# A change to a kernel

A Trainium2 kernel in raw Bass. Each change is traced through the code before it is run; then its result is given, and at the end why.

## The inputs

From the reference program:

~~~python
D_MODEL = 1024
BATCH = 1
SEQ = 256
DEPTH = 2
DEC_BATCH = 8
DEC_SEQ = 1
PAST_LEN = 2048
PAGE_SIZE = 128
D_MIX = D_MODEL
D_CONV = D_MIX // 2
D_LRU = D_MIX - D_CONV
N_LRU_HEADS = 8
LRU_HEAD_DIM = D_LRU // N_LRU_HEADS
SHORT_CONV_W = 3
LRU_CONV_W = 4
LRU_C = 8.0
D_IN = 3 * D_CONV + 2 * D_LRU
N_MEM = 256
N_MEM_HEADS = 4
MEM_HEAD_DIM = D_MODEL // N_MEM_HEADS
D_FF = 2816
N_EXPERTS = 8
TOP_K = 2
D_FF_EXPERT = 1408
N_DENSE = (DEPTH + 1) // 2
N_MOE = DEPTH // 2
EPS = 1e-6
kernel_name = 'hybrid_shortconv_rglru_xattn_moe_step'
~~~

The reference program's inputs, by name, type and shape:

~~~text
x_prompt: float32 [1, 256, 1024]
x_sample: float32 [8, 1, 1024]
state_shortconv: float32 [2, 8, 2, 512]
state_lru_conv: float32 [2, 8, 3, 512]
state_lru_h: float32 [2, 8, 512]
cache_mem_k: float32 [2, 8, 256, 4, 256]
cache_mem_v: float32 [2, 8, 256, 4, 256]
mem_prompt: float32 [1, 256, 1024]
norm_mix: float32 [2, 1024]
w_in: float32 [2, 1024, 2560]
w_short_conv: float32 [2, 3, 512]
w_lru_conv: float32 [2, 4, 512]
b_lru_conv: float32 [2, 512]
w_lru_a: float32 [2, 8, 64, 64]
b_lru_a: float32 [2, 512]
w_lru_x: float32 [2, 8, 64, 64]
b_lru_x: float32 [2, 512]
lru_lambda: float32 [2, 512]
norm_conv_out: float32 [2, 512]
norm_lru_out: float32 [2, 512]
w_mix_out: float32 [2, 1024, 1024]
norm_xattn: float32 [2, 1024]
norm_mem: float32 [2, 1024]
w_q: float32 [2, 1024, 1024]
w_k: float32 [2, 1024, 1024]
w_v: float32 [2, 1024, 1024]
w_o: float32 [2, 1024, 1024]
norm_ffn: float32 [2, 1024]
w_ff_gate: float32 [1, 1024, 2816]
w_ff_up: float32 [1, 1024, 2816]
w_ff_down: float32 [1, 2816, 1024]
w_router: float32 [1, 1024, 8]
w_moe_gate: float32 [1, 8, 1024, 1408]
w_moe_up: float32 [1, 8, 1024, 1408]
w_moe_down: float32 [1, 8, 1408, 1024]
norm_final: float32 [1024]
~~~

## The kernel

This version passes the check below. Parts that the changes do not touch are left out, as marked.

~~~python
import concourse.bass as bass
from concourse import mybir
from contextlib import ExitStack
import numpy as np
D = 1024
KT = D // 128
SEQ, DEC = 256, 8
T = SEQ + DEC
DEPTH = 2
G = 4
NZ = 20
MEM = 256
# ... lines 13 to 15 left out
E, FE = 8, 1408
FET = FE // 128
EPS = 1e-6
AREA = 20800
# ... lines 20 to 22 left out
GQ, DQ = 352, 256
TT = ((0, 128), (128, 128), (256, 8))
PAIR_CHUNKS = 24
# ... lines 26 to 31 stand in the diff
LAYER0 = (0, LAYER_CHUNKS + FFN_CHUNKS)
GU0, DOWN0 = LAYER_CHUNKS, LAYER_CHUNKS + 22
MOE0 = LAYER0[1] + LAYER_CHUNKS
# ... lines 35 to 46 left out
PK = {}
_at = 0
for _k, _n in _w.items():
    PK[_k] = _at
# ... lines 51 to 54 left out
def build(nc, x_in, mem_in, pk_in, dense_in, gu_in, down_in, moe_in, lru_in, router_in, cache_in,
# ... lines 56 to 58 left out
    ALU, ACT, AX = mybir.AluOpType, mybir.ActivationFunctionType, mybir.AxisListType
    ctx = ExitStack()
    with ctx:
        def sb(name, shape, dt=f32):
            return ctx.enter_context(nc.sbuf_tensor(name, shape, dt))
        def sem(name):
            return ctx.enter_context(nc.semaphore(name))
# ... lines 66 to 69 left out
        a_hi = sb("a_hi", [128, KT, T], f32r)
        a_lo = sb("a_lo", [128, KT, T], f32r)
        pk = sb("pk", [128, DEPTH, NPK])
        ones = sb("ones", [128, 128])
        ident = sb("ident", [128, 128])
        epsb = sb("epsb", [128, 1])
        warm = sb("warm", [128, 1])
        sml = sb("sml", [128, G, NOC])
        nsp = sb("nsp", [128, DEPTH, 2, G])
        spt = sb("spt", [128, 4, DEPTH, G])
        rt = sb("rt", [128, T])
        rstd = sb("rstd", [128, T])
# ... lines 82 to 84 left out
        base = probe - AREA * 4
        def at(name, offset, shape, dt=f32):
            size = int(np.prod(shape[1:])) * (2 if dt == bf16 else 4)
            assert offset + size <= AREA * 4, name
            return nc.alloc_sbuf_tensor_at(name, shape, dt, offset=base + offset)
# ... lines 90 to 99 left out
        sq = at("sq", 40960, [128, KT, T])
# ... lines 101 to 103 left out
        hf = at("hf", 71040, [128, KT, T])
# ... lines 105 to 111 left out
        o_s = at("o_s", 75008, [128, D])
        h_hi = at("h_hi", 24576, [128, FFT, T], f32r)
# ... lines 114 to 121 stand in the diff
        xg_lo = at("xg_lo", 32768, [128, KT, 256], f32r)
        oh = at("oh", 40960, [128, 3, 256], f32r)
        oht = at("oht", 44032, [128, 2, T], f32r)
        sgm = at("sgm", 46144, [128, 2, GQ])
        hm = at("hm", 48960, [128, FE])
        hx_hi, hx_lo = ([at(f"{nm}{e}", 54592 + 5632 * (2 * e + part), [128, FET, 128], f32r) for e in range(2)]
                        for part, nm in enumerate(("hx_hi", "hx_lo")))
        lg = at("lg", 32768, [128, T])
        rw = at("rw", 33824, [128, KT, E])
        iot_i = at("iot_i", 34080, [128, 128], i32)
        lt = at("lt", 34592, [128, 3, E])
        top = at("top", 34688, [128, 3, 8])
        topi = at("topi", 34784, [128, 3, 8], u32)
        topf = at("topf", 34880, [128, 3, 8])
        m1 = at("m1", 80576, [128, 3, E])
        m2 = at("m2", 80672, [128, 3, E])
        msk = at("msk", 35168, [128, 3, E], bf16)
        gt = at("gt", 80768, [128, 3, 4])
        tri = at("tri", 35296, [128, 128], bf16)
# ... lines 141 to 146 stand in the diff
        cnt_i = at("cnt_i", 80512, [128, 8], i32)
        gs = at("gs", 80544, [128, 2])
        ps = ctx.enter_context(nc.psum_tensor("ps", [128, 8, 512], f32))
        raw_full = [sem(f"raw_full{i}") for i in range(RAWS)]
        spare_full = [sem(f"spare_full{i}") for i in range(2)]
        hi_done, lo_done, pe_done, evac = sem("hi_done"), sem("lo_done"), sem("pe_done"), sem("evac")
# ... lines 153 to 155 left out
        consts, dve_c = sem("consts"), sem("dve_chain")
        n_sq, n_ss, n_rt, n_h, n_hi, n_lo = (sem(n) for n in (
            "norm_squares", "norm_sum", "norm_root", "norm_scaled", "norm_hi", "norm_lo"))
# ... lines 159 to 167 left out
        comb_ready, sp_ready = sem("combine_weights"), sem("softplus_ready")
        n_fold, pool_c, iu_done, sc_done = (sem(n) for n in (
            "norm_squares_folded", "pool_chain", "lru_gated_input", "short_conv_done"))
        cache_used, zeros, cx_done = sem("cache_used"), sem("masks_zeroed"), sem("short_conv_input")
        silu_done, ff_h = sem("silu_done"), sem("ff_h_ready")
        tk_mm, tk_cp, wr_ready, lg_mm, lg_cp, lt_mm, rk_in, rk_mm, route = (sem(n) for n in (
            "tok_major_mm", "tok_major_copied", "router_split", "logits_mm", "logits_copied", "logits_t_mm",
# ... lines 175 to 182 stand in the diff
        class Chain:
            def __init__(self, eng, s):
                self.eng, self.sem, self.n, self.off = eng, s, 0, 0
            def __call__(self, ins):
                ins.then_inc(self.sem, 1)
# ... lines 188 to 194 stand in the diff
            return buf[:, 4 * e + q, 0:DQ]
# ... lines 196 to 209 stand in the diff
        @block.sync
        def _(sp):
# ... lines 212 to 269 left out
            for j in range(2):
                sp.wait_ge(n_h, nh_of("fin", 4 * j + 4))
                sp.dma_start(y_out[:, 4 * j:4 * j + 4], hf[:, 4 * j:4 * j + 4]).then_inc(s_y, 16)
            sp.wait_ge(s_y, 32)
        @block.gpsimd
        def _(pool):
            fold_chain = Chain(pool, pool_c)
            def fold(name, buf):
                for j in range(3):
                    pool.wait_ge(n_sq, sq_of(name, j + 1))
                    fold_chain(pool.tensor_tensor(buf[:, 2 * j], buf[:, 2 * j], buf[:, 2 * j + 1], ALU.add))
                    fold_chain.wait()
                    if j:
                        ins = pool.tensor_tensor(buf[:, 0], buf[:, 0], buf[:, 2 * j], ALU.add)
                        if j == 1:
                            fold_chain(ins)
                        else:
                            ins.then_inc(n_fold, 1)
            def fold_group(name, buf):
                pool.wait_ge(n_sq, sq_of(name, 1))
                fold_chain(pool.tensor_tensor(buf[:, 0:2], buf[:, 0:2], buf[:, 2:4], ALU.add))
                fold_chain.wait()
                pool.tensor_tensor(buf[:, 0], buf[:, 0], buf[:, 1], ALU.add).then_inc(n_fold, 1)
            pool.memset(ones[:], 1.0).then_inc(consts, 1)
            pool.memset(ident[:], 0.0).then_inc(consts, 1)
# ... lines 295 to 298 left out
            for l in range(DEPTH):
# ... lines 300 to 327 left out
                if l == DEPTH - 1:
# ... lines 329 to 332 left out
                    pool.memset(wr_hi[:].bitcast(f32), 0.0).then_inc(consts, 1)
                    pool.memset(wr_lo[:].bitcast(f32), 0.0).then_inc(consts, 1)
# ... lines 335 to 345 stand in the diff
                if l == 0:
                    fold("mix1", sq_d)
        @block.scalar
        def _(act):
            def hi(off, k, s):
# ... lines 351 to 357 left out
            def step(off, k, body=None, first=False):
                if not first:
                    hi(off, k + 2, 0)
                if body:
                    body()
                if first:
                    hi(off, k + 2, 0)
                hi(off, k + 2, 1)
            def load_table(function):
                act.activation(warm[:], epsb[:], function)
            def square(dst, src):
                act.activation(dst, src, ACT.Square).then_inc(n_sq, 1)
            def root(name, scale):
                w = MEM if name == "mem" else T
                act.wait_ge(n_ss, order[name] + 1)
                act.activation(rt[:, 0:w], ps[:, 4, 0:w], ACT.Sqrt, bias=epsb[:, 0:1], scale=scale).then_inc(n_rt, 1)
            def norm_hi(name, src, dst, ks=range(0, KT, 2)):
                for k in ks:
                    act.wait_ge(n_h, nh_of(name, k + 2))
                    act.activation(dst[:, k:k + 2], src(k), ACT.Copy).then_inc(n_hi, 1)
            def of(buf):
                return lambda k: buf[:, k:k + 2]
            def x_square(k, j, buf):
                def body():
                    act.wait_ge(evac, k + 1)
                    square(buf[:, 2 * j:2 * j + 2], x[:, 2 * j:2 * j + 2])
                return body
# ... lines 385 to 402 left out
            for l in range(DEPTH):
# ... lines 404 to 409 left out
                    def body():
                        for t in (t0, t0 + 1):
                            act.wait_ge(gates_mm, G * l + t + 1)
                            act.activation(rg[:, t], ps[:, 4 + 2 * (t % 2), 0:T], ACT.Sigmoid,
                                           bias=P[:, PK["b_a"] + t:PK["b_a"] + t + 1]).then_inc(gates_act, 1)
                            act.activation(ig[:, t], ps[:, 5 + 2 * (t % 2), 0:T], ACT.Sigmoid,
                                           bias=P[:, PK["b_x"] + t:PK["b_x"] + t + 1]).then_inc(gates_act, 1)
# ... lines 417 to 480 left out
                for g in range(2):
                    act.activation(a_hi[:, :, SEQ + 4 * g:SEQ + 4 * g + 4], sample_out(g), ACT.Copy).then_inc(at_hi, 1)
# ... lines 483 to 498 stand in the diff
                        def body():
                            act.wait_ge(pe_done, off * 2 + (2 * k + 2))
                            act.wait_ge(evac, off + (k - 1))
                            act.activation(sg[k % 2][:], ps[:, 2 * (k % 2), 0:T], ACT.Silu).then_inc(silu_done, 1)
                        return body
                    with act.Fori(0, 5) as i:
                        for u in range(RAWS):
                            step(i * RAWS, GU0 + u, silu(i * RAWS, GU0 + u))
                    for k in range(GU0 + 20, GU0 + 22):
# ... lines 508 to 529 stand in the diff
                with act.Fori(0, 4) as p:
                    it = r * 4 + p
# ... lines 532 to 538 left out
                    for e in range(2):
                        for q in range(4):
                            k = MOE0 + 8 * e + 2 * q
# ... lines 542 to 548 stand in the diff
                            step(off, k + 1)
                    for e in range(2):
                        for q in range(4):
# ... lines 552 to 559 stand in the diff
                                    hidden_hi(1)
# ... lines 561 to 569 left out
        def _(dve):
            chain = Chain(dve, dve_c)
            def col(l, name, i):
                c = PK[name] + i
                return pk[:, l, c:c + 1]
            def lo(off, k, s):
                c, w = halves(k)[s]
                m = 2 * k + s
                dve.wait_ge(hi_done, off * 2 + (m + 1))
                dve.tensor_tensor(wlo[m % 4][:, 0:w], raw[:, k % RAWS, c:c + w], whi[m % 4][:, 0:w].bitcast(f32),
                                  ALU.subtract).then_inc(lo_done, 1)
# ... lines 581 to 665 left out
            for l in range(DEPTH):
# ... lines 667 to 839 left out
                for g in range(2):
                    c = SEQ + 4 * g
                    dve.tensor_tensor(a_lo[:, :, c:c + 4], sample_out(g), a_hi[:, :, c:c + 4].bitcast(f32),
                                      ALU.subtract).then_inc(at_lo, 1)
# ... lines 844 to 854 stand in the diff
                        chain.wait()
# ... lines 856 to 861 stand in the diff
                    dve.wait_ge(s_kv, 32)
                    dve.wait_ge(n_lo, pair_of("m1", 4))
# ... lines 864 to 884 left out
                    for j in range(8):
                        k = DOWN0 + j
                        step(0, k, lambda: dve.tensor_tensor(x[:, j, :], x[:, j, :], ps[:, 2 * (k % 2), 0:T], ALU.add))
            dve.wait_ge(scat_add, 1)
            dve.wait_ge(lg_mm, 1)
# ... lines 890 to 896 stand in the diff
                chain(dve.max(top[:, i], lt[:, i]))
# ... lines 898 to 904 stand in the diff
            numbers = iot[:, 0:E].unsqueeze(1).to_broadcast([128, 3, E])
            for c, m in ((0, m1), (1, m2)):
                chain(dve.tensor_tensor(m[:], numbers, topf[:, :, c:c + 1].to_broadcast([128, 3, E]), ALU.is_equal))
            chain.wait()
            for m in (m1, m2):
# ... lines 910 to 915 stand in the diff
            chain.wait()
            chain(dve.tensor_reduce(cnt[:, 0:1], ps[:, 3, 0:E], AX.X, ALU.max))
# ... lines 918 to 921 left out
            def one_hots(n):
# ... lines 923 to 926 left out
                                                ALU.is_equal)
# ... lines 928 to 942 stand in the diff
            chain(dve.reciprocal(gt[:, :, 3], gt[:, :, 2]))
# ... lines 944 to 946 left out
            chain(dve.tensor_tensor(m1[:], m1[:], gt[:, :, 3:4].to_broadcast([128, 3, E]), ALU.mult))
# ... lines 948 to 955 stand in the diff
                with dve.Fori(0, 4) as p:
                    it = r * 4 + p
                    off = r * 96 + p * 24
                    def hidden_lo(e):
                        for b in range(3):
                            w = 512 if b < 2 else 384
                            dve.wait_ge(hx_h, it * 6 + (3 * e + b + 1))
                            dve.tensor_tensor(hx_lo[e][:, 4 * b:4 * b + w // 128].rearrange("p a c -> p (a c)"),
# ... lines 964 to 969 stand in the diff
                            dve.tensor_tensor(x[:, f], x[:, f], ps[:, 4 + f % 4, 0:T], ALU.add).then_inc(scat_add, 1)
# ... lines 971 to 993 stand in the diff
                    for e in range(2):
# ... lines 995 to 1010 left out
        def _(pe):
            def mm3(out, w_hi, w_lo, m_hi_, m_lo_, first, last):
                pe.matmul(out, w_hi, m_hi_, start=first, stop=False)
                pe.matmul(out, w_hi, m_lo_, start=False, stop=False)
                return pe.matmul(out, w_lo, m_hi_, start=False, stop=last)
# ... lines 1016 to 1031 left out
                def body(k, s):
                    for i in range(KT):
                        if beside and s == 0 and i == 4:
                            beside()
                        last = slab(k, s, i, m_h, m_l, w)
                    return last
# ... lines 1038 to 1075 left out
            def folded_sum(name, src):
                pe.wait_ge(n_fold, FOLDED.index(name) + 1)
                pe.wait_ge(n_rt, order[name])
                pe.matmul(ps[:, 4, 0:T], ones[:], src[:, 0], start=True, stop=False)
                pe.wait_ge(n_sq, sq_of(name, 4))
                pe.matmul(ps[:, 4, 0:T], ones[:], src[:, 6], start=False, stop=False)
                pe.matmul(ps[:, 4, 0:T], ones[:], src[:, 7], start=False, stop=True).then_inc(n_ss, 1)
            def group_sum(name, src):
# ... lines 1084 to 1089 stand in the diff
            for l in range(DEPTH):
# ... lines 1091 to 1100 left out
                    def body(k, s):
                        if s == 1:
                            fn()
                        return values(k, s)
# ... lines 1105 to 1222 left out
                pe.wait_ge(at_lo, 6 * l + 6)
# ... lines 1224 to 1289 stand in the diff
            with pe.Fori(0, rounds) as r:
                with pe.Fori(0, 4) as p:
                    it = r * 4 + p
                    off = r * 96 + p * 24
# ... lines 1294 to 1305 stand in the diff
                        return last
# ... lines 1307 to 1326 left out
                    def scatter(f0, f1):
                        for f in range(f0, f1):
# ... lines 1329 to 1333 left out
                            for e in range(2):
                                for part, y in enumerate((a_hi, a_lo)):
# ... lines 1336 to 1360 stand in the diff
                        pe.wait_ge(hx_l, it * 6 + (3 * e + 3))
                        for c in range(4):
# ... lines 1363 to 1365 left out
                            if 2 <= 4 * e + c < 6:
                                if 4 * e + c == 2:
# ... lines 1368 to 1374 stand in the diff
            for j in range(4):
# ... lines 1376 to 1420 left out
    ins = dict(x_in=x_in, mem_in=mem_in, pk_in=np.stack(packs, axis=1), dense_in=np.stack(layers), gu_in=gu,
               down_in=down, moe_in=moe, lru_in=lru, router_in=router, cache_in=np.concatenate([kc, vc], axis=1))
# ... lines 1423 to 1425 left out
    ins = {f"{k}_dram": c(v) for k, v in ins.items()}
# ... lines 1427 to 1440 left out
~~~

## The check

Each version is built for the chip and then run in the instruction-level simulator with its race detector on. The run must end, and the outputs must be finite and agree with the reference within bounds. A version can fail by a data race, a semaphore race, a deadlock, NaN or inf, wrong values, a read of memory that it has not written, or a refusal by the build. The simulator fills memory that was never written with NaN and refuses most reads of bytes that still belong to an earlier tile.

## Change 1, to the kernel above

~~~diff
--- before.py
+++ after.py
@@ -26,6 +26,7 @@
 CACHES = 16
 RING_CACHES = 12
 HW = 1536
+SEL = 128 + 2 * 8 + 2
 K_A, IN, V, K_B, MIX, K_C, Q, O = 0, 2, 12, 16, 17, 21, 22, 26
 LAYER_CHUNKS = 30
 FFN_CHUNKS = 30
@@ -114,8 +115,11 @@
         h_lo = at("h_lo", 47808, [128, FFT, T], f32r)
         sg = [at(f"sg{i}", 71040 + 1056 * i, [128, T]) for i in range(2)]
         hff = [at(f"hff{i}", 73152 + 1056 * i, [128, T]) for i in range(2)]
-        ht_hi = at("ht_hi", 0, [128, 3, D], f32r)
-        ht_lo = at("ht_lo", 12288, [128, 3, D], f32r)
+        xb = at("xb", 49408, [128, 2, KT, T], f32r)
+        xb_hi, xb_lo = xb[:, 0], xb[:, 1]
+        ht = at("ht", 0, [128, 2, 2, D], f32r)
+        hts = at("hts", 16384, [128, D], f32r)
+        sel = at("sel", 20480, [128, 3, SEL], f32r)
         wr_hi = at("wr_hi", 24576, [128, KT, 128], f32r)
         wr_lo = at("wr_lo", 28672, [128, KT, 128], f32r)
         xg_hi = at("xg_hi", 24576, [128, KT, 256], f32r)
@@ -141,6 +145,11 @@
         one_b = at("one_b", 35552, [128, 128], bf16)
         cnt = at("cnt", 80832, [128, 8])
         valid = at("valid", 35840, [128, 3, E])
+        one_8 = at("one_8", 35936, [128, 128], bf16)
+        tri_8 = at("tri_8", 36192, [128, 128], bf16)
+        rtk = at("rtk", 80864, [128, 3])
+        rsk = at("rsk", 80896, [128, 3])
+        rs = at("rs", 80928, [128, 2])
         iot = at("iot", 79488, [128, 128])
         comb = at("comb", 80000, [128, 3, E + 2])
         rk = at("rk", 80128, [128, 3, 4, E])
@@ -175,8 +184,10 @@
             "rank_in", "rank_mm", "routed"))
         g_in, g_exp, sp_in, sp_exp, ya_done, gs_cp = (sem(n) for n in (
             "gate_diff", "gate_exp", "softplus_in", "softplus_exp", "ya_ready", "slot_gate_ready"))
-        oh_ready, ga_mm, ga_hi, ga_lo, oht_mm, oht_cp, gs_mm = (sem(n) for n in (
-            "onehot_ready", "gather_mm", "gather_hi", "gather_lo", "onehot_t_mm", "onehot_t_ready", "slot_gate_mm"))
+        oh_ready, ga_mm, ga_hi, ga_lo, oht_mm, oht_cp = (sem(n) for n in (
+            "onehot_ready", "gather_mm", "gather_hi", "gather_lo", "onehot_t_mm", "onehot_t_ready"))
+        xb_h, xb_l, tok_ss, tok_rt, sel_id = (sem(n) for n in (
+            "ffn_in_hi", "ffn_in_lo", "token_sums", "token_roots", "slot_select_ident"))
         m_silu, hx_mm, hx_h, hx_l, y_h, scat_mm, scat_add = (sem(n) for n in (
             "moe_silu", "moe_ht_mm", "moe_ht_hi", "moe_ht_lo", "moe_y_hi", "scatter_mm",
             "scatter_added"))
@@ -188,7 +199,8 @@
                 self.n += 1
             def wait(self):
                 self.eng.wait_ge(self.sem, self.n + self.off)
-        NORMS = ["mem", "mix0", "co0", "lo0", "xattn0", "ffn0", "mix1", "co1", "lo1", "xattn1", "ffn1", "fin"]
+        SQUARED = ["mem", "mix0", "co0", "lo0", "xattn0", "ffn0", "mix1", "co1", "lo1", "xattn1", "ffn1", "fin"]
+        NORMS = [name for name in SQUARED if name != "ffn1"]
         order = {name: i for i, name in enumerate(NORMS)}
         FOLDED = ["co0", "lo0", "xattn0", "ffn0", "mix1", "co1", "lo1", "xattn1", "ffn1"]
         def y_part(buf, e, q):
@@ -196,14 +208,14 @@
         def sample_out(g):
             return ps[:, 0:2, :].rearrange("p a (k c) -> p (a k) c", c=128)[:, :, 4 * g:4 * g + 100:33]
         block = ctx.enter_context(nc.Block())
-        SPLITS = ["m0", "mix0", "g0", "xattn0", "ffn0", "m1", "mix1", "g1", "xattn1", "ffn1", "fin"]
+        SPLITS = ["m0", "mix0", "g0", "xattn0", "ffn0", "m1", "mix1", "g1", "xattn1", "fin"]
         def nh_of(name, k):
             return KT * SPLITS.index(name) + k
         def pair_of(name, k):
             return 4 * SPLITS.index(name) + k
         def sq_of(name, k):
             n = 0
-            for q in NORMS:
+            for q in SQUARED:
                 if q == name:
                     return n + k
                 n += 1 if q[:2] in ("co", "lo") else 4
@@ -335,11 +347,17 @@
                     pool.iota(iot_i[:], pattern=[[1, 128]], base=0, channel_multiplier=0).then_inc(consts, 1)
                     pool.memset(one_b[:], 1.0).then_inc(consts, 1)
                     pool.memset(valid[:], 1.0).then_inc(consts, 1)
-                    pool.memset(ht_hi[:, 2].bitcast(f32), 0.0).then_inc(consts, 1)
-                    pool.memset(ht_lo[:, 2].bitcast(f32), 0.0).then_inc(consts, 1)
+                    pool.memset(hts[:].bitcast(f32), 0.0).then_inc(consts, 1)
+                    pool.memset(sel[:].bitcast(f32), 0.0).then_inc(consts, 1)
                     pool.wait_ge(consts, 11)
-                    pool.affine_select(out=valid[:, 2], in_=valid[:, 2], compare_op=ALU.is_gt, fill=0.0, base=DEC,
+                    pool.affine_select(out=valid[:, 2], in_=valid[:, 2], compare_op=ALU.is_gt, fill=0.0, base=2 * DEC,
                                        pattern=[[0, E]], channel_multiplier=-1).then_inc(consts, 1)
+                    pool.affine_select(out=one_8[:], in_=one_b[:], compare_op=ALU.is_gt, fill=0.0, base=DEC,
+                                       pattern=[[0, 128]], channel_multiplier=-1).then_inc(consts, 1)
+                    pool.affine_select(out=tri_8[:].rearrange("p (a c) -> p a c", c=DEC),
+                                       in_=one_b[:].rearrange("p (a c) -> p a c", c=DEC), compare_op=ALU.is_gt,
+                                       fill=0.0, base=0, pattern=[[0, 128 // DEC], [1, DEC]],
+                                       channel_multiplier=-1).then_inc(consts, 1)
                     pool.affine_select(out=tri[:], in_=one_b[:], compare_op=ALU.is_gt, fill=0.0, base=0,
                                        pattern=[[1, 128]], channel_multiplier=-1).then_inc(consts, 1)
                 fold(f"ffn{l}", sq)
@@ -483,16 +501,41 @@
                 load_table(ACT.Sqrt)
                 hi(0, L + O + 1, 0)
                 hi(0, L + O + 1, 1)
-                for j in range(4):
-                    if j < 3 or l == 0:
-                        step(0, L + O + j, x_square(L + O + j, j, sq))
-                    else:
-                        x_square(L + O + 3, 3, sq)()
-                root(f"ffn{l}", 1.0 / D)
-                norm_hi(f"ffn{l}", of(hf), a_hi)
+                def ffn_in(j):
+                    def body():
+                        act.wait_ge(evac, L + O + j + 1)
+                        for k in (2 * j, 2 * j + 1):
+                            act.activation(xb_hi[:, k], x[:, k], ACT.Copy,
+                                           scale=P[:, PK["g_ffn"] + k:PK["g_ffn"] + k + 1]).then_inc(xb_h, 1)
+                        square(sq[:, 2 * j:2 * j + 2], x[:, 2 * j:2 * j + 2])
+                        if j:
+                            token_major(j - 1)
+                    return body
+                def token_major(j):
+                    c = slice(256 * j, 256 * j + 256)
+                    for t in range(2):
+                        act.wait_ge(tk_mm, 3 * j + t + 1)
+                        act.activation(ht[:, t, :, c], ps[:, 4 + t, :].rearrange("p (h c) -> p h c", h=2),
+                                       ACT.Copy).then_inc(tk_cp, 1)
+                    act.wait_ge(tk_mm, 3 * j + 3)
+                    act.activation(hts[0:2 * DEC, c], ps[0:2 * DEC, 6, 0:256], ACT.Copy).then_inc(tk_cp, 1)
                 if l:
+                    for j in range(3):
+                        step(0, L + O + j, ffn_in(j))
+                    ffn_in(3)()
+                    token_major(3)
+                    act.wait_ge(tok_ss, 1)
+                    act.activation(rtk[:, 0:2], ps[:, 0, 0:4].rearrange("p (t c) -> p t c", c=2)[:, :, 0], ACT.Sqrt,
+                                   bias=epsb[:, 0:1], scale=1.0 / D).then_inc(tok_rt, 1)
+                    act.activation(rtk[0:DEC, 2:3], ps[0:DEC, 0, 4:5], ACT.Sqrt, bias=epsb[0:DEC, 0:1],
+                                   scale=1.0 / D).then_inc(tok_rt, 1)
+                    load_table(ACT.Exp)
                     step(0, L + O + 3)
                 if l == 0:
+                    for j in range(4):
+                        step(0, L + O + j, x_square(L + O + j, j, sq))
+                    root(f"ffn{l}", 1.0 / D)
+                    norm_hi(f"ffn{l}", of(hf), a_hi)
                     norm_hi("m1", lambda k: hf[:, k:k + 2, 0:MEM], m_hi)
                     act.wait_ge(n_lo, pair_of("m1", 4))
                     def silu(off, k):
@@ -508,22 +551,15 @@
                         step(0, k, silu(0, k))
                     for j in range(8):
                         step(0, DOWN0 + j, x_square(DOWN0 + j, j // 2, sq_d) if j % 2 else None)
-            for i in range(6):
-                t, half = i // 2, i % 2
-                w = TT[t][1]
-                for part, dst in enumerate((ht_hi, ht_lo)):
-                    act.wait_ge(tk_mm, 2 * i + part + 1)
-                    act.activation(dst[0:w, t, half * 512:half * 512 + 512], ps[0:w, 4 + 2 * (i % 2) + part, :],
-                                   ACT.Copy).then_inc(tk_cp, 1)
             def gather_hi(n, gs=range(4)):
                 for g in gs:
-                    act.wait_ge(ga_mm, n * 8 + (2 * g + 1))
-                    act.activation(xg_hi[:, 2 * g:2 * g + 2, :], ps[:, 4 + 2 * (g % 2), :].rearrange(
+                    act.wait_ge(ga_mm, n * 4 + (g + 1))
+                    act.activation(xg_hi[:, 2 * g:2 * g + 2, :], ps[:, 4 + g, :].rearrange(
                         "p (a c) -> p a c", a=2), ACT.Copy).then_inc(ga_hi, 1)
-            gather_hi(0)
             act.wait_ge(g_in, 1)
             act.activation(gt[:, :, 1], gt[:, :, 0], ACT.Exp).then_inc(g_exp, 1)
             load_table(ACT.Silu)
+            gather_hi(0)
             act.wait_ge(route, 1)
             rounds = act.value_load(cnt_i[0:1, 0:1], min_val=1, max_val=3)
             with act.Fori(0, rounds) as r:
@@ -542,7 +578,10 @@
                             def silu_q():
                                 act.wait_ge(pe_done, off * 2 + (2 * k + 2))
                                 act.wait_ge(evac, off + (k - 2))
-                                act.activation(sgm[:, q % 2], ps[:, k % 4, 0:GQ], ACT.Silu).then_inc(m_silu, 1)
+                                if e == 0 and q == 0:
+                                    act.wait_ge(gs_cp, it + 1)
+                                act.activation(sgm[:, q % 2], ps[:, k % 4, 0:GQ], ACT.Silu,
+                                               scale=rs[:, e:e + 1]).then_inc(m_silu, 1)
                                 if e and q == 0:
                                     hidden_hi(0)
                             step(off, k, silu_q)
@@ -552,8 +591,6 @@
                             k = MOE0 + 16 + 4 * e + q
                             def scaled_hi():
                                 act.wait_ge(pe_done, off * 2 + (2 * k + 2))
-                                if e == 0 and q == 0:
-                                    act.wait_ge(gs_cp, it + 1)
                                 act.activation(y_part(a_hi, e, q), ps[:, k % 4, 0:DQ], ACT.Copy,
                                                scale=gs[:, e:e + 1]).then_inc(y_h, 1)
                                 if e == 0 and q == 0:
@@ -844,11 +881,17 @@
                 lo(0, L + O, 1)
                 for s in range(2):
                     lo(0, L + O + 1, s)
+                def ffn_in(j):
+                    for k in (2 * j, 2 * j + 1):
+                        dve.wait_ge(xb_h, k + 1)
+                        dve.scalar_tensor_tensor(out=xb_lo[:, k], in0=x[:, k], scalar=col(l, "g_ffn", k),
+                                                 in1=xb_hi[:, k].bitcast(f32), op0=ALU.mult,
+                                                 op1=ALU.subtract).then_inc(xb_l, 1)
                 for j in range(4):
                     step(0, L + O + j, lambda: add_x(L + O + j, j),
-                         (lambda: norm("ffn1", "g_ffn", l)) if l and j == 3 else None, late=bool(l) and j == 3)
+                         (lambda: ffn_in(j)) if l else None, split=not l or j < 3)
                     if l and j == 1:
-                        dve.wait_ge(consts, 13)
+                        dve.wait_ge(consts, 15)
                         dve.wait_ge(s_rw, 16)
                         chain(dve.tensor_copy(wr_hi[:, :, 0:E], rw[:]))
                         chain(dve.tensor_copy(iot[:], iot_i[:]))
@@ -856,6 +899,9 @@
                         dve.tensor_tensor(wr_lo[:, :, 0:E], rw[:], wr_hi[:, :, 0:E].bitcast(f32),
                                           ALU.subtract).then_inc(wr_ready, 1)
                         dve.memset(lt[:], 0.0).then_inc(scat_add, 1)
+                        for t in range(2):
+                            chain(dve.tensor_copy(sel[:, t, 0:128], ident[:]))
+                        dve.tensor_copy(sel[0:DEC, 2, 0:128], ident[0:DEC]).then_inc(sel_id, 1)
                 if l == 0:
                     norm("ffn0", "g_ffn", 0)
                     mem_operand(1)
@@ -890,7 +936,7 @@
             dve.tensor_copy(lg[0:E], ps[0:E, 0, 0:T]).then_inc(lg_cp, 1)
             dve.wait_ge(lt_mm, 1)
             chain.wait()
-            for i, (c0, w) in enumerate(TT):
+            for i, w in enumerate((128, 128, 2 * DEC)):
                 chain(dve.tensor_copy(lt[0:w, i], ps[0:w, 1, i * E:(i + 1) * E]))
             chain.wait()
             for i in range(3):
@@ -898,7 +944,7 @@
             chain.wait()
             for i in range(3):
                 chain(dve.max_index(topi[:, i], top[:, i], lt[:, i]))
-            dve.tensor_tensor(gt[:, :, 0], top[:, :, 1], top[:, :, 0], ALU.subtract).then_inc(g_in, 1)
+            chain(dve.tensor_tensor(gt[:, :, 2], top[:, :, 1], top[:, :, 0], ALU.subtract))
             chain.wait()
             chain(dve.tensor_copy(topf[:], topi[:]))
             chain.wait()
@@ -910,6 +956,12 @@
                 chain(dve.tensor_tensor(m[:], m[:], valid[:], ALU.mult))
             chain.wait()
             dve.tensor_tensor(msk[:], m1[:], m2[:], ALU.add).then_inc(rk_in, 1)
+            dve.wait_ge(tok_rt, 2)
+            chain(dve.reciprocal(rsk[:, 0:2], rtk[:, 0:2]))
+            chain(dve.reciprocal(rsk[0:DEC, 2:3], rtk[0:DEC, 2:3]))
+            chain.wait()
+            chain(dve.tensor_tensor(gt[:, 0:2, 0], gt[:, 0:2, 2], rsk[:, 0:2], ALU.mult))
+            dve.tensor_tensor(gt[0:DEC, 2, 0:1], gt[0:DEC, 2, 2:3], rsk[0:DEC, 2:3], ALU.mult).then_inc(g_in, 1)
             dve.wait_ge(rk_mm, 1)
             chain(dve.scalar_tensor_tensor(out=rk[:, :, 3], in0=ps[:, 2, 0:3 * E].rearrange("p (i e) -> p i e", i=3),
                                            scalar=1.0, in1=msk[:], op0=ALU.add, op1=ALU.mult))
@@ -928,15 +980,15 @@
                 ins.then_inc(oh_ready, 1)
             def gather_lo(n, gs=range(4)):
                 for g in gs:
-                    dve.wait_ge(ga_mm, n * 8 + (2 * g + 2))
-                    dve.tensor_copy(xg_lo[:, 2 * g:2 * g + 2, :],
-                                    ps[:, 5 + 2 * (g % 2), :].rearrange("p (a c) -> p a c", a=2)).then_inc(ga_lo, 1)
+                    dve.wait_ge(ga_hi, n * 4 + (g + 1))
+                    dve.tensor_tensor(xg_lo[:, 2 * g:2 * g + 2, :],
+                                      ps[:, 4 + g, :].rearrange("p (a c) -> p a c", a=2),
+                                      xg_hi[:, 2 * g:2 * g + 2, :].bitcast(f32), ALU.subtract).then_inc(ga_lo, 1)
             one_hots(0)
             chain(dve.tensor_scalar(cnt[:, 1:2], cnt[:, 0:1], 128.5, 1.0, ALU.is_gt, ALU.add))
             chain(dve.tensor_scalar(cnt[:, 2:3], cnt[:, 0:1], 256.5, None, ALU.is_gt))
             chain.wait()
             dve.tensor_tensor(cnt_i[:, 0:1], cnt[:, 1:2], cnt[:, 2:3], ALU.add).then_inc(route, 1)
-            gather_lo(0)
             dve.wait_ge(g_exp, 1)
             chain(dve.tensor_scalar(gt[:, :, 2], gt[:, :, 1], 1.0, None, ALU.add))
             chain.wait()
@@ -948,8 +1000,25 @@
             chain(dve.tensor_tensor(m2[:], m2[:], gt[:, :, 2:3].to_broadcast([128, 3, E]), ALU.mult))
             chain.wait()
             chain(dve.tensor_tensor(comb[:, :, 0:E], m1[:], m2[:], ALU.add))
-            chain.wait()
-            dve.tensor_copy(comb[:, :, E:E + 2], comb[:, :, 0:2]).then_inc(comb_ready, 1)
+            gather_lo(0, (0,))
+            chain.wait()
+            dve.wait_ge(sel_id, 1)
+            for w, i in ((128, slice(0, 2)), (DEC, slice(2, 3))):
+                hi, lw = sel[0:w, i, 128:128 + E], sel[0:w, i, 128 + E:128 + 2 * E]
+                chain(dve.tensor_copy(hi, comb[0:w, i, 0:E]))
+                chain(dve.tensor_copy(sel[0:w, i, 128 + 2 * E], rsk[0:w, i]))
+                chain.wait()
+                chain(dve.tensor_tensor(lw, comb[0:w, i, 0:E], hi.bitcast(f32), ALU.subtract))
+                ins = dve.tensor_tensor(sel[0:w, i, 129 + 2 * E], rsk[0:w, i], sel[0:w, i, 128 + 2 * E].bitcast(f32),
+                                        ALU.subtract)
+                if w == DEC:
+                    chain.wait()
+                    ins.then_inc(comb_ready, 1)
+                else:
+                    chain(ins)
+            gather_lo(0, range(1, 4))
+            lo(0, MOE0 + 1, 0)
+            lo(0, MOE0 + 1, 1)
             dve.wait_ge(route, 1)
             rounds = dve.value_load(cnt_i[0:1, 0:1], min_val=1, max_val=3)
             with dve.Fori(0, rounds) as r:
@@ -964,6 +1033,18 @@
                                               ps[:, 4 + b, 0:w],
                                               hx_hi[e][:, 4 * b:4 * b + w // 128].rearrange("p a c -> p (a c)")
                                               .bitcast(f32), ALU.subtract).then_inc(hx_l, 1)
+                    def slot_values():
+                        dve.wait_ge(oht_mm, it + 1)
+                        for u in range(2):
+                            got = ps[:, 6 + u, 0:3 * SEL].rearrange("p (i c) -> p i c", c=SEL)
+                            pair = got[:, :, 128:128 + 2 * E].rearrange("p i (h c) -> p i h c", c=E)
+                            dve.tensor_reduce(gs[:, u:u + 1], pair[:, :, :, bass.ds(p * 2 + u, 1)], AX.XYZ, ALU.add)
+                            ins = dve.tensor_reduce(rs[:, u:u + 1], got[:, :, 128 + 2 * E:SEL], AX.XY, ALU.add)
+                        ins.then_inc(gs_cp, 1)
+                        for u in range(2):
+                            got = ps[:, 6 + u, 0:3 * SEL].rearrange("p (i c) -> p i c", c=SEL)
+                            dve.tensor_copy(oht[:, u, 0:SEQ].rearrange("p (i c) -> p i c", c=128), got[:, 0:2, 0:128])
+                            dve.tensor_copy(oht[:, u, SEQ:T], got[:, 2, 0:DEC]).then_inc(oht_cp, 1)
                     def scattered(f0, f1):
                         for f in range(f0, f1):
                             dve.wait_ge(scat_mm, it * 8 + (f + 1))
@@ -971,23 +1052,18 @@
                     for e in range(2):
                         for q in range(4):
                             k = MOE0 + 8 * e + 2 * q
+                            if e == 0 and q == 0:
+                                slot_values()
                             lo(off, k + 2, 0)
                             lo(off, k + 2, 1)
                             lo(off, k + 3, 0)
                             dve.wait_ge(m_silu, it * 8 + (4 * e + q + 1))
                             dve.wait_ge(pe_done, off * 2 + (2 * k + 4))
-                            dve.tensor_tensor(hm[:, q * GQ:(q + 1) * GQ], sgm[:, q % 2], ps[:, (k + 1) % 4, 0:GQ],
-                                              ALU.mult).then_inc(evac, 2)
+                            dve.scalar_tensor_tensor(out=hm[:, q * GQ:(q + 1) * GQ], in0=ps[:, (k + 1) % 4, 0:GQ],
+                                                     scalar=rs[:, e:e + 1], in1=sgm[:, q % 2], op0=ALU.mult,
+                                                     op1=ALU.mult).then_inc(evac, 2)
                             lo(off, k + 3, 1)
                             if e == 0 and q == 0:
-                                for u in range(2):
-                                    dve.wait_ge(oht_mm, it * 2 + (u + 1))
-                                    dve.tensor_copy(oht[:, u], ps[:, 6 + u, 0:T]).then_inc(oht_cp, 1)
-                                dve.wait_ge(gs_mm, it + 1)
-                                for u in range(2):
-                                    ins = dve.tensor_copy(gs[:, u:u + 1],
-                                                          ps[:, 4, bass.ds(p * 2 + ((E + 2) * u + u), 1)])
-                                ins.then_inc(gs_cp, 1)
                                 one_hots(it + 1)
                             if e and q == 0:
                                 hidden_lo(0)
@@ -1084,6 +1160,30 @@
                 pe.wait_ge(n_fold, FOLDED.index(name) + 1)
                 pe.wait_ge(n_rt, order[name])
                 pe.matmul(ps[:, 4, 0:T], ones[:], src[:, 0], start=True, stop=True).then_inc(n_ss, 1)
+            def logits(j):
+                if j == 0:
+                    pe.wait_ge(wr_ready, 1)
+                pe.wait_ge(xb_l, 2 * j + 2)
+                for i in (2 * j, 2 * j + 1):
+                    last = mm3(ps[:, 7, 0:T], wr_hi[:, i], wr_lo[:, i], xb_hi[:, i], xb_lo[:, i], i == 0, i == KT - 1)
+                if j == 3:
+                    last.then_inc(lg_mm, 1)
+            def token_major(j):
+                if j:
+                    pe.wait_ge(tk_cp, 3 * j)
+                else:
+                    pe.wait_ge(n_rt, order["xattn1"] + 1)
+                for t in range(2):
+                    c = slice(128 * t, 128 * t + 128)
+                    for part, src in enumerate((xb_hi, xb_lo)):
+                        for a in range(2):
+                            last = pe.transpose(ps[:, 4 + t, 256 * part + 128 * a:256 * part + 128 * a + 128],
+                                                src[:, 2 * j + a, c].bitcast(f32), ident[:])
+                    last.then_inc(tk_mm, 1)
+                for a in range(2):
+                    last = pe.transpose(ps[0:2 * DEC, 6, 128 * a:128 * a + 128],
+                                        xb[:, :, 2 * j + a, SEQ:T].bitcast(f32), ident[:])
+                last.then_inc(tk_mm, 1)
             pe.wait_ge(consts, 4)
             for j in range(4):
                 sum_pair("mem", sq, j, w=MEM)
@@ -1224,66 +1324,52 @@
                 chunk(0, L + O, by_a)
                 for j in range(1, 4):
                     chunk(0, L + O + j, by_a)
-                folded_sum(f"ffn{l}", sq)
+                    if l:
+                        logits(j - 1)
+                        token_major(j - 1)
                 if l == 0:
+                    folded_sum(f"ffn{l}", sq)
                     first_chunk(GU0, "ffn0", a_hi, a_lo, T)
                     chunks(GU0 + 1, 20, by_a)
                     chunk(0, GU0 + 21, by_a)
                     for j in range(8):
                         chunk(0, DOWN0 + j, down)
-            pe.wait_ge(wr_ready, 1)
-            pe.wait_ge(evac, MOE0)
-            for i in range(KT):
-                if i % 2 == 0:
-                    pe.wait_ge(n_lo, pair_of("ffn1", i // 2 + 1))
-                last = mm3(ps[:, 0, 0:T], wr_hi[:, i], wr_lo[:, i], a_hi[:, i], a_lo[:, i], i == 0, i == KT - 1)
-            last.then_inc(lg_mm, 1)
-            def token_major(i):
-                t, half = i // 2, i % 2
-                c0, w = TT[t]
-                if i >= 2:
-                    pe.wait_ge(tk_cp, 2 * i - 2)
-                else:
-                    pe.wait_ge(n_rt, order["ffn1"] + 1)
-                for part, src in enumerate((a_hi, a_lo)):
-                    for f in range(4):
-                        last = pe.transpose(ps[0:w, 4 + 2 * (i % 2) + part, f * 128:f * 128 + 128],
-                                            src[:, 4 * half + f, c0:c0 + w].bitcast(f32), ident[:])
-                    last.then_inc(tk_mm, 1)
-            token_major(0)
+            logits(3)
+            token_major(3)
             pe.wait_ge(lg_cp, 1)
             for i, (c0, w) in enumerate(TT):
-                last = pe.transpose(ps[0:w, 1, i * E:(i + 1) * E], lg[0:E, c0:c0 + w], ident[0:E, 0:E])
+                turned = lg[0:E, c0:c0 + w] if i < 2 else lg[0:E, SEQ:T].unsqueeze(1).to_broadcast([E, 2, DEC])
+                w = w if i < 2 else 2 * DEC
+                last = pe.transpose(ps[0:w, 1, i * E:(i + 1) * E], turned, ident[0:E, 0:E])
             last.then_inc(lt_mm, 1)
-            for i in range(1, 4):
-                token_major(i)
+            pe.wait_ge(n_fold, FOLDED.index("ffn1") + 1)
+            pe.wait_ge(n_sq, sq_of("ffn1", 4))
+            for i, (c0, w) in enumerate(TT):
+                for n, f in enumerate((0, 6, 7)):
+                    last = pe.matmul(ps[0:w, 0, 2 * i:2 * i + 2], sq[:, f, c0:c0 + w], ones[:, 0:2], start=n == 0,
+                                     stop=n == 2)
+            last.then_inc(tok_ss, 1)
             pe.wait_ge(rk_in, 1)
             for i in range(3):
                 for j in range(i + 1):
-                    pe.matmul(ps[:, 2, i * E:(i + 1) * E], tri[:] if j == i else one_b[:], msk[:, j],
-                              start=j == 0, stop=j == i)
+                    below = (tri_8 if i == 2 else tri) if j == i else one_b
+                    pe.matmul(ps[:, 2, i * E:(i + 1) * E], below[:], msk[:, j], start=j == 0, stop=j == i)
             for j in range(3):
-                last = pe.matmul(ps[:, 3, 0:E], one_b[:], msk[:, j], start=j == 0, stop=j == 2)
+                last = pe.matmul(ps[:, 3, 0:E], (one_8 if j == 2 else one_b)[:], msk[:, j], start=j == 0, stop=j == 2)
             last.then_inc(rk_mm, 1)
-            token_major(4)
-            token_major(5)
             pe.wait_ge(tk_cp, 12)
-            ohf = oh[:].bitcast(f32)
             def gather(n, gs=range(4)):
                 for g in gs:
                     if g == 0:
                         pe.wait_ge(oh_ready, n + 1)
-                    if g >= 2:
-                        pe.wait_ge(ga_hi, n * 4 + (g - 1))
-                        pe.wait_ge(ga_lo, n * 4 + (g - 1))
-                    for part, src in enumerate((ht_hi, ht_lo)):
-                        for a in range(2):
-                            f = 2 * g + a
-                            for i in range(3):
-                                last = pe.matmul(ps[:, 4 + 2 * (g % 2) + part, a * 256:a * 256 + 256],
-                                                 src[:, i, f * 128:f * 128 + 128], oh[:, i, :],
-                                                 start=i == 0, stop=i == 2)
-                        last.then_inc(ga_mm, 1)
+                    for a in range(2):
+                        f = slice((2 * g + a) * 128, (2 * g + a) * 128 + 128)
+                        out = ps[:, 4 + g, a * 256:a * 256 + 256]
+                        for part in range(2):
+                            for i in range(2):
+                                pe.matmul(out, ht[:, i, part, f], oh[:, i, :], start=i == 0 and part == 0, stop=False)
+                        last = pe.matmul(out, hts[:, f], oh[:, 2, :], start=False, stop=True)
+                    last.then_inc(ga_mm, 1)
             gather(0)
             pe.wait_ge(route, 1)
             rounds = pe.value_load(cnt_i[0:1, 0:1], min_val=1, max_val=3)
@@ -1294,12 +1380,25 @@
                     def expert_chunk(k, body, e):
                         pe.wait_ge(evac, off + (k - 3))
                         for s in range(2):
+                            if k == MOE0 and s:
+                                slots()
                             pe.wait_ge(lo_done, off * 2 + (2 * k + s + 1))
                             body(k, s, e).then_inc(pe_done, 1)
+                    def slots():
+                        pe.wait_ge(comb_ready, 1)
+                        pe.wait_ge(scat_add, it * 8 + 1)
+                        pe.wait_ge(ga_lo, it * 4 + 4)
+                        for u in range(2):
+                            for i in range(3):
+                                last = pe.matmul(ps[:, 6 + u, i * SEL:i * SEL + SEL], oh[:, i, 128 * u:128 * u + 128],
+                                                 sel[:, i], start=i == 0, stop=i == 2, skip_group_check=True)
+                        last.then_inc(oht_mm, 1)
                     def gate_up(k, s, e):
                         h = (2 * k + s) % 4
                         t = slice(128 * e, 128 * e + 128)
                         for i in range(4 * s, 4 * s + 4):
+                            if k == MOE0 and i % 2 == 0:
+                                pe.wait_ge(ga_lo, it * 4 + (i // 2 + 1))
                             w = slice((i - 4 * s) * GQ, (i - 4 * s + 1) * GQ)
                             last = mm3(ps[:, k % 4, 0:GQ], xg_hi[:, i, t], xg_lo[:, i, t], whi[h][:, w],
                                        wlo[h][:, w], i == 0, i == KT - 1)
@@ -1336,25 +1435,9 @@
                                     last = pe.matmul(ps[:, 4 + f % 4, 0:T], y_part(y, e, f // 2)[:, w], oht[:, e],
                                                      start=e == 0 and part == 0, stop=e == 1 and part == 1)
                             last.then_inc(scat_mm, 1)
-                    pe.wait_ge(ga_hi, it * 4 + 4)
-                    pe.wait_ge(ga_lo, it * 4 + 4)
                     for e in range(2):
                         for c in range(8):
                             expert_chunk(MOE0 + 8 * e + c, gate_up, e)
-                            if e == 0 and c == 0:
-                                pe.wait_ge(comb_ready, 1)
-                                pe.wait_ge(scat_add, it * 8 + 1)
-                                for u in range(2):
-                                    for i in range(3):
-                                        last = pe.transpose(ps[:, 6 + u, i * 128:i * 128 + 128],
-                                                            ohf[:, i, 128 * u:128 * u + 128], ident[:])
-                                    last.then_inc(oht_mm, 1)
-                                for u in range(2):
-                                    for i in range(3):
-                                        last = pe.matmul(ps[:, 4, (E + 2) * u:(E + 2) * u + E + 2],
-                                                         ohf[:, i, 128 * u:128 * u + 128], comb[:, i],
-                                                         start=i == 0, stop=i == 2)
-                                last.then_inc(gs_mm, 1)
                             if e and c == 0:
                                 turn(0)
                     for e in range(2):
@@ -1368,7 +1451,6 @@
                                     pe.wait_ge(hx_l, it * 6 + 6)
                                 gather(it + 1, (4 * e + c - 2,))
                             if e and c == 2:
-                                pe.wait_ge(ga_hi, it * 4 + 8)
                                 pe.wait_ge(ga_lo, it * 4 + 8)
                                 scatter(0, 4)
                     scatter(4, 8)
~~~

### Trace

1. Hunks in order.
   - SEL = 146.
   - ht_hi/ht_lo become xb (49408), ht (0), hts (16384) and sel (20480).
   - one_8, tri_8, rtk, rsk and rs are added; gs_mm is dropped; xb_h, xb_l, tok_ss, tok_rt and sel_id are added.
   - ffn1 leaves NORMS and SPLITS but stays in SQUARED and FOLDED.
   - Pool: new memsets and selects, consts up to 15.
   - ACT: ffn_in and token_major inside the layer-1 O steps; the tk_mm/tk_cp order, gather_hi and the silu scale change.
   - DVE: ffn_in in the O steps, `split=` replaces `late=`, 16-row lt, rsk, sel, slot_values.
   - PE: logits/token_major after each O chunk, token sums in bank 0, gather in banks 4 to 7, slots in banks 6 and 7.

2. Space. xb is 2·8·264·4 = 16896 bytes, 49408 to 66304; sq ends at 40960+8448 = 49408, so they touch without overlap. ht is 16384 bytes, hts 4096 (to 20480), sel 3·146·4 = 1752 (to 22232), below wr_hi at 24576. one_8 runs 35936 to 36192 and tri_8 to 36448, after valid (35840+96 = 35936). rtk, rsk and rs end at 80936, below 83200. Which cross-attention buffers lie at 0 to 22232 stands in lines left out.

3. consts. Is 15 the right count? The old code waited for 11 before the selects and 13 after two selects. Two memsets replace two memsets and two selects are added, so 11 then 15. `dve.wait_ge(consts, 15)` agrees.

4. Does ACT write hts[0:16] before Pool has zeroed it? ACT waits on tk_mm. PE raises tk_mm in token_major(0), after logits(0), which has `pe.wait_ge(wr_ready, 1)`. DVE raises wr_ready after consts reaches 15. The order is complete through that chain, which makes wr_ready a condition of the first tk_mm.

5. Decoder rows. `xb[:, :, 2 * j + a, SEQ:T]` gives 16 columns, hi then lo, so hts rows 0 to 7 are hi and 8 to 15 lo. lt holds the eight logits rows twice through the broadcast `[E, 2, DEC]`. valid keeps rows below 16. tri_8 has p < c in each group of 8 and one_8 has p < 8, so both copies get the same rank and the count includes each once. sel row block 2 is filled for rows 0 to 7 only, so slot values are not doubled.

6. PSUM bits. slots() writes columns 0, 146 and 292 of bank 6+u, ending at 438 ≤ 512. Only i = 0 has start; the zero region is the bank, so i = 1 and 2 find clear bits and overwrite. In gather the start for a = 1 clears the bits of a = 0, which is already complete. Values are right.

7. Now the layer-1 O loop, with O for chunk L+O. ACT code: `step(0, L + O + j, ffn_in(j))`, where step is `hi(off, k + 2, 0)`, body, `hi(off, k + 2, 1)`. For j = 1:
   - hi(O+3, 0);
   - wait evac for O+1, two xb_h (total 4), one square;
   - `if j: token_major(j - 1)`, so `act.wait_ge(tk_mm, 1)`, then 2, then 3;
   - only afterwards hi(O+3, 1).

8. PE at that point: chunk O, chunk O+1, then for j = 1 `logits(0)` and `token_major(0)`. Chunk O+1 needs lo_done through O+1, which precedes the loop. The tk_mm increments follow on the same queue, so while wr_ready is 0, tk_mm stays 0.

9. DVE: before the loop `lo(0, L + O, 1)` and both halves of O+1. Then step(O+0), step(O+1), and after step(O+1) returns, `if l and j == 1:`, which raises wr_ready. What does step(O+1) itself split? Its body is left out, so count the halves around it.
   - Entering the loop, splitting is complete through O+1.
   - The added lines after comb_ready do `lo(0, MOE0 + 1, 0)` and `lo(0, MOE0 + 1, 1)`, and the MoE loop starts at MOE0+2.
   - The four steps must therefore cover exactly O+2, O+3 and MOE0 (= O+4), six halves. Step 3 has split False, leaving three steps with two halves each.
   - In layer 0, four split steps likewise advance four chunks.
   So step(k) handles chunk k+2, as ACT's step does, and step(O+1) contains lo(O+3, 1).

10. lo has `dve.wait_ge(hi_done, off * 2 + (m + 1))` with m = 2(L+O+3)+1, so it needs hi_done ≥ 2(L+O+3)+2. That last increment is ACT's hi(O+3, 1), behind the tk_mm waits of step 7. The cycle:
   - ACT waits for tk_mm 1;
   - PE's token_major(0) is behind `wait_ge(wr_ready, 1)`;
   - DVE's wr_ready is behind lo(O+3, 1);
   - lo(O+3, 1) needs hi(O+3, 1), which ACT issues after the tk_mm wait.
   VectorE and ScalarE queues are strict FIFO, as the Trainium skill's PSUM page states, and PE's wait sits in program order, so nothing slips past. Could the half be split in a later DVE step? Splitting is complete through O+1 on entry, and a deferral would leave a half of MOE0 over at the end, which no printed line does. Only an irregular unseen step could escape.

11. Did the earlier version have this cycle? Its ACT bodies at O+j waited on evac only, and tk_mm came after the whole loop. The wait inside step(O+1) is new, while wr_ready kept its place after DVE's step(O+1).

12. Remaining places. one_hots(0) overwrites sq only after tok_rt, which follows tok_ss, so the sum reads are finished. lg_mm now uses bank 7 in logits(3), but the printed context still copies `ps[0:E, 0, 0:T]`, so is the copy reading the wrong bank?
   That line, `dve.tensor_copy(lg[0:E], ps[0:E, 0, 0:T]).then_inc(lg_cp, 1)`, is unchanged, while logits writes `ps[:, 7, 0:T]`. Nothing printed moves the logits to bank 0, where the last O chunks' product lies. The routing would come from the wrong data: a second fault, wrong values, reached only if the O loop finishes.

13. Weighing. The bank mismatch is visible in full but lies downstream: DVE reaches the copy only after lg_mm, which follows logits(3). The wait cycle at O+1 comes first and holds on every schedule, given the half count of step 9. The forecast is a hang in the layer-1 output projection, with wrong values as the alternative if the unseen step differs.

Verdict before the run: it deadlocks (chance of passing: 3 in 100).

### Result

The version was refused by the build.

~~~text
AssertionError: matmul: the stationary operand (lhsT) lowers to [[4224, 128], [2112, 2], [1, 8]], which must be a [K, M] pattern with exactly one free dimension (got 3 dims including the partition dim); slice or rearrange lhsT so its free dims merge (the compiler back end: "RHS AP can only have one free dimension")
  line 1511, in kernel: build(nc, *aps)
  line 1086, in build: @block.tensor
  line 1329, in _: token_major(j - 1)
  line 1184, in token_major: last = pe.transpose(ps[0:2 * DEC, 6, 128 * a:128 * a + 128],
~~~

## Trying a fix

The build refuses `token_major`'s decoder transpose. `xb[:, :, 2 * j + a, SEQ:T]` is its lhsT: 128 partitions of 4224 elements, two parts KT·T = 2112 apart, eight columns. These two free dims cannot merge. The new `turned` broadcast `[E, 2, DEC]` has the same shape. A repair must supply 16 contiguous columns: separate transposes would put the low rows at partition 8, not a column-tile start. Staging buffers keep the 16-row scheme.

Behind the refusal stand the likely deadlock of steps 7 to 10 (ACT's `tk_mm` wait precedes a half that `wr_ready` needs) and step 12's wrong bank. Also, ACT's `Exp` reads `gt[:, :, 0]`, whose third block the change writes only in rows 0 to 7. These must be mended too.

~~~diff
--- before.py
+++ after.py
@@ -121,4 +121,6 @@
         hts = at("hts", 16384, [128, D], f32r)
         sel = at("sel", 20480, [128, 3, SEL], f32r)
+        xb_dec = at("xb_dec", 22240, [128, KT, 2 * DEC])
+        lg_dec = at("lg_dec", 22752, [128, 2 * DEC])
         wr_hi = at("wr_hi", 24576, [128, KT, 128], f32r)
         wr_lo = at("wr_lo", 28672, [128, KT, 128], f32r)
@@ -509,6 +511,4 @@
                                            scale=P[:, PK["g_ffn"] + k:PK["g_ffn"] + k + 1]).then_inc(xb_h, 1)
                         square(sq[:, 2 * j:2 * j + 2], x[:, 2 * j:2 * j + 2])
-                        if j:
-                            token_major(j - 1)
                     return body
                 def token_major(j):
@@ -523,5 +523,8 @@
                     for j in range(3):
                         step(0, L + O + j, ffn_in(j))
+                        if j:
+                            token_major(j - 1)
                     ffn_in(3)()
+                    token_major(2)
                     token_major(3)
                     act.wait_ge(tok_ss, 1)
@@ -888,4 +891,8 @@
                                                  in1=xb_hi[:, k].bitcast(f32), op0=ALU.mult,
                                                  op1=ALU.subtract).then_inc(xb_l, 1)
+                    dve.wait_ge(xb_l, 4 * j + 2)
+                    for h, part in enumerate((xb_hi, xb_lo)):
+                        dve.tensor_copy(xb_dec[:, 2 * j:2 * j + 2, DEC * h:DEC * h + DEC],
+                                        part[:, 2 * j:2 * j + 2, SEQ:T].bitcast(f32)).then_inc(xb_l, 1)
                 for j in range(4):
                     step(0, L + O + j, lambda: add_x(L + O + j, j),
@@ -934,5 +941,7 @@
             dve.wait_ge(scat_add, 1)
             dve.wait_ge(lg_mm, 1)
-            dve.tensor_copy(lg[0:E], ps[0:E, 0, 0:T]).then_inc(lg_cp, 1)
+            dve.tensor_copy(lg[0:E], ps[0:E, 7, 0:T]).then_inc(lg_cp, 1)
+            for h in range(2):
+                dve.tensor_copy(lg_dec[0:E, DEC * h:DEC * h + DEC], ps[0:E, 7, SEQ:T]).then_inc(lg_cp, 1)
             dve.wait_ge(lt_mm, 1)
             chain.wait()
@@ -945,5 +954,6 @@
             for i in range(3):
                 chain(dve.max_index(topi[:, i], top[:, i], lt[:, i]))
-            chain(dve.tensor_tensor(gt[:, :, 2], top[:, :, 1], top[:, :, 0], ALU.subtract))
+            for c in (0, 2):
+                chain(dve.tensor_tensor(gt[:, :, c], top[:, :, 1], top[:, :, 0], ALU.subtract))
             chain.wait()
             chain(dve.tensor_copy(topf[:], topi[:]))
@@ -1164,5 +1174,5 @@
                 if j == 0:
                     pe.wait_ge(wr_ready, 1)
-                pe.wait_ge(xb_l, 2 * j + 2)
+                pe.wait_ge(xb_l, 4 * j + 4)
                 for i in (2 * j, 2 * j + 1):
                     last = mm3(ps[:, 7, 0:T], wr_hi[:, i], wr_lo[:, i], xb_hi[:, i], xb_lo[:, i], i == 0, i == KT - 1)
@@ -1183,5 +1193,5 @@
                 for a in range(2):
                     last = pe.transpose(ps[0:2 * DEC, 6, 128 * a:128 * a + 128],
-                                        xb[:, :, 2 * j + a, SEQ:T].bitcast(f32), ident[:])
+                                        xb_dec[:, 2 * j + a], ident[:])
                 last.then_inc(tk_mm, 1)
             pe.wait_ge(consts, 4)
@@ -1337,7 +1347,7 @@
             logits(3)
             token_major(3)
-            pe.wait_ge(lg_cp, 1)
+            pe.wait_ge(lg_cp, 3)
             for i, (c0, w) in enumerate(TT):
-                turned = lg[0:E, c0:c0 + w] if i < 2 else lg[0:E, SEQ:T].unsqueeze(1).to_broadcast([E, 2, DEC])
+                turned = lg[0:E, c0:c0 + w] if i < 2 else lg_dec[0:E, :]
                 w = w if i < 2 else 2 * DEC
                 last = pe.transpose(ps[0:w, 1, i * E:(i + 1) * E], turned, ident[0:E, 0:E])
~~~

Both stationary operands become one run of 16 columns. `xb_l` now counts four per pair, so `4 * j + 4` covers the staged copies, and `lg_cp` counts three. The buffers end at 22816, between `sel` and `wr_hi`, where the old `ht_lo` lay. ACT issues both halves before its `tk_mm` wait, which opens the cycle. The risk is an unseen reader of those bytes, or another fault in the PE code that the refusal hid; passing is somewhat likelier than not. Chance of passing: 60 in 100.

The patched version failed with a data race.

~~~text
RaceCondition: Single-core race (core 0)
WRITE(warm) without proper synchronization with prior op WRITE(warm) which is Activation instruction #379, but this WRITE is only synchronized with Activation instructions through #378.
Prior Instruction I-1690 : ACT Activation out=[dt.float32@warm_set:[[1, 128], [1, 1]]] in=[dt.float32@epsb_set:[[1, 128], [1, 1]], 0, 1, 0] func=ActivationFunctionType.Exp 
Current Instruction I-1698 : ACT Activation out=[dt.float32@warm_set:[[1, 128], [1, 1]]] in=[dt.float32@epsb_set:[[1, 128], [1, 1]], 0, 1, 0] func=ActivationFunctionType.Silu 
~~~

### A second try, on top of the first

The first fault is gone: the build accepts the kernel and the run reaches ACT's router code. A race that the refusal hid now shows.

`warm` is written by `load_table(ACT.Exp)`, instruction #379, then by `load_table(ACT.Silu)`, ordered only through #378. The change put the `Exp` load after the last `tok_rt` root. DVE raises `g_in` after waiting for `tok_rt` 2, so ACT's `g_in` wait proves that root, likely #378, but not the load behind it. Nothing ACT awaits before the `Silu` load depends on anything later of its own.

A repair can give ACT proof that #379 finished. The gate's `Exp` follows it on ACT and raises `g_exp`; waiting for that supplies it. Moving `gather_hi(0)` forward would not: `ga_mm` follows `oh_ready`, raised before DVE waits for `g_exp`.

~~~diff
--- before.py
+++ after.py
@@ -562,4 +562,5 @@
             act.wait_ge(g_in, 1)
             act.activation(gt[:, :, 1], gt[:, :, 0], ACT.Exp).then_inc(g_exp, 1)
+            act.wait_ge(g_exp, 1)
             load_table(ACT.Silu)
             gather_hi(0)
~~~

ACT waits on an increment that its own preceding instruction raises, so no cycle can form, and `g_exp` keeps its count of 1 for DVE. The wait orders the `Silu` load after everything ACT issued up to the gate's `Exp`, the earlier write of `warm` included. What remains is a fault further on, in `slot_values`, the MoE rounds or the final norm, which the run may not have reached. The printed waits there appear to close, so passing is likelier than not. Chance of passing: 66 in 100.

The patched version passed the check.

The run confirms the patched version as a whole; it was not run on a chip. No run tested the bank, `gt` or `tk_mm` edits alone. The patch cures both reported faults. No printed line reads `warm`, so as far as the printed code shows the race could not change an output; the wait makes the order that the check asks for. The first try's "must supply 16 contiguous columns" is too strict: 16 columns at one constant step also form one free dimension. That ACT awaits "Nothing" later of its own is partly a guess, since the waits in `hi` are left out, though the race message agrees.

## Why change 1 failed

The rule is in the build's message: a stationary operand has exactly one free dimension. Before the change, the transposes sliced one axis, as in `src[:, 4 * half + f, c0:c0 + w]`, and met it.

The race message gives a second rule: two writes of the same SBUF bytes need proven order even on one engine. The change added the `Exp` load, an earlier writer of `warm`, with no such proof before the `Silu` load.

On a chip. The build refuses this version, so no program exists and nothing reaches a chip.

The trace in hindsight. Step 5 went wrong. It said that the slice of `xb` "gives 16 columns" and accepted the broadcast `[E, 2, DEC]` as well. It checked which rows would result, assuming without a check that PE can take such operands. The build stopped at the slice of `xb`, so no run tested the broadcast. Step 13's forecast of a hang was wrong too: the build refuses the kernel before any wait can run.

The cycle of steps 7 to 10 was never run, and it rests on the body of DVE's `step`, which is left out. In the patched version ACT calls `token_major(j - 1)` after `step` returns, so the second half no longer stands behind `tk_mm`. The bank mismatch of step 12 was not run either; the patched version reads `ps[0:E, 7, 0:T]`.

No step visited `gt`. The change writes only `gt[0:DEC, 2, 0:1]` of column 0 in the last token block, while ScalarE reads all of `gt[:, :, 0]` for Exp. The patched version first fills that column in every row; what happens without this was not run.

No step paired the two loads that write `warm`; the first try's run showed that race.

To carry over. When a change feeds a matmul or transpose a slice across two axes or a broadcast, write the stationary operand as step and count pairs and see that its free dims merge into one, before tracing waits.
